# A change to a kernel

A Trainium2 kernel in raw Bass. Each change is traced through the code before it is run; then its result is given, and at the end why.

## The inputs

From the reference program:

~~~python
D_MODEL = 1024
BATCH = 1
SEQ = 1024
DEPTH = 1
N_BRANCH = 4
BW = 256
EPS = 1e-6
RWKV_HEADS = 4
RWKV_HEAD = BW // RWKV_HEADS
RWKV_DECAY_LORA = 64
RWKV_A_LORA = 64
RWKV_SHIFT_WIDTH = 3 * BW + RWKV_DECAY_LORA + RWKV_A_LORA
RWKV_LN_EPS = 64e-5
HGRN_HEADS = 4
HGRN_EXPAND = BW // HGRN_HEADS
HGRN_VHEAD = BW // HGRN_HEADS
HGRN_CHUNK = 64
RET_HEADS = 4
RET_VHEAD = BW // RET_HEADS
RET_QKHEAD = RET_VHEAD // 2
RET_QK = RET_HEADS * RET_QKHEAD
RET_CHUNK = 128
ROPE_BASE = 10000.0
LRU_BLOCKS = 4
LRU_BLOCK = BW // LRU_BLOCKS
CONV_WIDTH = 4
LRU_C = 8.0
IN_SPLITS = (
    BW, BW, BW, RWKV_DECAY_LORA, RWKV_A_LORA, BW,
    BW, BW, BW, BW,
    RET_QK, RET_QK, BW, BW,
    BW, BW,
    N_BRANCH * D_MODEL,
)
IN_WIDTH = sum(IN_SPLITS)
kernel_name = "hybrid_rwkv7_hgrn2_retnet_rglru_trunk"
~~~

The reference program's inputs, by name, type and shape:

~~~text
x: float32 [1, 1024, 1024]
c: float32 [1, 1024]
norm_g: float32 [1, 1024]
w_mod: float32 [1, 1024, 3072]
b_mod: float32 [1, 3072]
w_in: float32 [1, 1024, 7552]
rwkv_mu: float32 [1, 896]
rwkv_w0: float32 [1, 256]
rwkv_w2: float32 [1, 64, 256]
rwkv_a0: float32 [1, 256]
rwkv_a2: float32 [1, 64, 256]
rwkv_kk: float32 [1, 256]
rwkv_ka: float32 [1, 256]
rwkv_rk: float32 [1, 256]
rwkv_ln_g: float32 [1, 256]
rwkv_ln_b: float32 [1, 256]
hgrn_lb: float32 [1, 256]
hgrn_norm_g: float32 [1, 256]
ret_norm_g: float32 [1, 256]
lru_conv_w: float32 [1, 4, 256]
lru_conv_b: float32 [1, 256]
lru_wa: float32 [1, 4, 64, 64]
lru_ba: float32 [1, 256]
lru_wx: float32 [1, 4, 64, 64]
lru_bx: float32 [1, 256]
lru_lam: float32 [1, 256]
w_branch: float32 [1, 4, 256, 1024]
w_out: float32 [1, 1024, 1024]
final_g: float32 [1024]
~~~

## The kernel

This version passes the check below. Parts that the changes do not touch are left out, as marked.

~~~python
from contextlib import ExitStack
import numpy as np
import concourse.bass as bass
from concourse import mybir
F32 = mybir.dt.float32
F32R = mybir.dt.float32r
ACT = mybir.ActivationFunctionType
ALU = mybir.AluOpType
P = 128
T = 1024
D = 1024
BW = 256
KT = D // P
HALF = 512
NT = T // P
# ... lines 16 to 22 left out
BQ, BF, BI, BG = 9, 11, 13, 15
CQ, CK, CV, CG = 17, 18, 19, 21
DX, DG = 23, 25
MG = 27
# ... lines 27 to 43 left out
BULK_D = [DX, DX + 1, DG, DG + 1]
BULK_A = [AR, AR + 1, AK, AK + 1, AV, AV + 1, AWA]
BULK_C = [CQ, CK, CV, CV + 1, CG, CG + 1]
# ... lines 47 to 49 left out
MERGE_TILES = [(b, m) for b in MERGE_BRANCHES for m in range(D // P)]
BULK = (BULK_D + BULK_A + BULK_C + [MG + 8 * b + m for b, m in MERGE_TILES[:16]] + BULK_B1 + BULK_B2
        + [MG + 8 * b + m for b, m in MERGE_TILES[16:]])
BULK_AT = {ct: n for n, ct in enumerate(BULK)}
Y_SLOT = {3: 2, 2: 6, 0: 2, 1: 10}
MERGED = 16
def build(nc, ins, out_d):
    x_d, w_mod_d, w_in_d, w_branch_d, w_out_d = (ins[n] for n in ("x", "w_mod", "w_in", "w_branch", "w_out"))
    with ExitStack() as ctx:
        def sb(name, shape, dt=F32):
            return ctx.enter_context(nc.sbuf_tensor(name, shape, dt))
        def sem(name):
            return ctx.enter_context(nc.semaphore(name))
        counts = {}
        def after(s):
            counts[s.name] = counts.get(s.name, 0) + 1
            return counts[s.name]
        s_params_landed = sem("params_landed")
        s_x_landed = [sem(f"x_landed{i}") for i in range(8)]
# ... lines 69 to 71 left out
        s_w_landed = [sem(f"w_landed{i}") for i in range(2)]
# ... lines 73 to 84 stand in the diff
        s_xn_ready = sem("xn_ready")
# ... lines 86 to 88 left out
        s_mod_read = sem("mod_read")
# ... lines 90 to 94 left out
        s_squares = sem("squares")
        s_head_sums = sem("head_sums")
        s_roots = sem("roots")
# ... lines 98 to 149 left out
        s_cond_ready = sem("cond_ready")
# ... lines 151 to 157 stand in the diff
        s_lb_exp = sem("lb_exp")
# ... lines 159 to 161 left out
        s_lru_q_ready = sem("lru_q_ready")
# ... lines 163 to 173 stand in the diff
        s_lb_ready = sem("lb_ready")
# ... lines 175 to 186 left out
        s_h_rms = sem("h_rms")
# ... lines 188 to 193 stand in the diff
        w_hi = [sb(f"w_hi{i}", [P, 4, P], F32R) for i in range(2)]
# ... lines 195 to 204 left out
        def slot(i):
            return slots[:, i, :]
        def pair(i):
            return slots[:, i:i + 2, :]
        def pc(name, j=0):
            a = PCOL[name][0] + j
            return par[:, a:a + 1]
# ... lines 212 to 220 left out
        cond, ssq, rs, gs, sh = (small[:, a:a + 8] for a in (0, 8, 16, 24, 32))
        sp8, omlb, lball = small[:, 40:42], small[:, 42:44], small[:, 44:46]
        sc1, sc2, sc3, sc4 = (small[:, a:a + 2] for a in (46, 48, 50, 52))
# ... lines 224 to 228 left out
        hn_f32 = [st(HALF * i, HALF) for i in range(4)]
        scratch = st(2048, T)
# ... lines 231 to 237 left out
        Ep = st(0, 260).rearrange("p (g t) -> p g t", t=65)
# ... lines 239 to 269 left out
        block = ctx.enter_context(nc.Block())
# ... lines 271 to 283 stand in the diff
                    if bi >= 1:
                        sp.wait_ge(s_w_lo_ready, 2 * bi + p - 1)
                    src = w_in_d[0, p * 512:(p + 1) * 512, ct * P:(ct + 1) * P]
                    sp.dma_start(w_raw[p][:, :, :], src.rearrange("(k p) c -> p k c", p=P)).then_inc(
                        s_w_landed[p], 16)
                if ct >= MG:
                    b, m = MERGE_TILES[merge]
                    if merge >= 2:
                        sp.wait_ge(s_br_done, 2 * (merge - 1))
                    src = w_branch_d[0, b, :, m * P:(m + 1) * P]
                    sp.dma_start(w_branch[merge % 2][:, :, :], src.rearrange("(k p) c -> p k c", p=P)).then_inc(
                        s_w_branch_landed[merge % 2], 16)
                    merge += 1
        @block.gpsimd
# ... lines 298 to 303 stand in the diff
                        if p == 0:
                            pool.wait_ge(s_w_first_used, bi)
                        else:
                            pool.wait_ge(s_proj_done, 2 * bi)
                    nc.gpsimd.tensor_copy(w_hi[p][:, :, :], w_raw[p][:, :, :]).then_inc(s_w_hi_ready, 1)
                    pool.wait_ge(s_w_hi_ready, after(s_w_hi_ready))
                    nc.gpsimd.tensor_tensor(w_lo[p][:, :, :], w_raw[p][:, :, :],
                                            w_hi[p][:, :, :].bitcast(F32), ALU.subtract).then_inc(s_w_lo_ready, 1)
# ... lines 312 to 318 stand in the diff
                    ct = BULK[bi]
                    banks = (0, 1) if bi % 2 == 0 else (2, 3)
                    if state["after_merge"]:
                        pe.wait_ge(s_merged, 2 * state["merge"])
                        pe.wait_ge(s_evac, 2 * bi)
                        state["after_merge"] = False
# ... lines 325 to 339 stand in the diff
                                t0 = (4 * n + i4) * P
                                for k4 in range(4):
                                    k = 4 * p + k4
                                    for q, (h, w) in enumerate(((hn_hi, w_hi), (hn_lo, w_hi), (hn_hi, w_lo))):
                                        last = mm(o, h[:, k, t0:t0 + P], w[p][:, k4, :],
                                                  start=(p == 0 and i4 == 0 and k4 == 0 and q == 0),
# ... lines 346 to 377 stand in the diff
                if mi:
                    pe.wait_ge(s_merged, 2 * mi - 1 + n)
                for k in range(2):
                    last = mm(bank[2 + n][:, :], w_branch[mi % 2][:, k, :], slot(y + k)[:, n * HALF:(n + 1) * HALF],
                              start=(k == 0), stop=(k == 1))
                last.then_inc(s_br_done, 1)
                if n == 1:
                    state["merge"] += 1
                    state["after_merge"] = True
            pe.wait_ge(s_tables_landed, TAB_DMAS)
            for u in range(16):
# ... lines 389 to 394 stand in the diff
                    last = pe.transpose(bank[4 + u % 4][:, i4 * P:(i4 + 1) * P],
                                        slot(MERGED + 4 * n + i4)[:, k * P:(k + 1) * P], ident)
                last.then_inc(s_xn_turned, 1)
                if u == 3:
                    pe.wait_ge(s_mod_acc, 8)
                    pe.wait_ge(s_ones_ready, 1)
# ... lines 401 to 408 stand in the diff
                for g in range(2):
                    for n in range(2):
                        q = 4 + 2 * g + n
                        pe.wait_ge(s_hn_f32_ready, 16)
                        if j:
# ... lines 414 to 420 stand in the diff
                    for n in range(2):
# ... lines 422 to 424 left out
                            pe.wait_ge(s_gates_ready, 8 + 2 * g + n + 1)
# ... lines 426 to 432 stand in the diff
                    for n in range(2):
                        mm(bank[4 + 2 * j + n][:, :], blockones,
# ... lines 435 to 447 stand in the diff
                    i = 4 * n + i4
# ... lines 449 to 459 left out
            for i in range(NT):
# ... lines 461 to 474 left out
                                  skip_group_check=True)
# ... lines 476 to 482 stand in the diff
            def rwkv_products(i):
                ts = slice(i * P, (i + 1) * P)
# ... lines 485 to 495 left out
                turn(bank[5][:, 384:512], k_end[:, 2:4, :]).then_inc(s_a_tm2_done, 1)
                for par in range(2):
                    r = slice(64 * par, 64 * par + 64)
                    for a, src in enumerate((b_hat, k_hat)):
                        for j in range(2):
                            for c in range(2):
# ... lines 502 to 508 stand in the diff
                    for j in range(2):
# ... lines 510 to 513 left out
            def each(f):
                for h in range(4):
                    for c in range(2):
                        last = f(h, slice(64 * c, 64 * c + 64), c)
                return last
            def rwkv_inverse(i):
# ... lines 520 to 542 stand in the diff
# ... lines 543 to 553 left out
                for h in range(4):
                    r = slice(64 * (h % 2), 64 * (h % 2) + 64)
# ... lines 556 to 562 stand in the diff
                    hc = slice(h * C, (h + 1) * C)
# ... lines 564 to 567 left out
                for h in range(4):
                    r = slice(64 * (h % 2), 64 * (h % 2) + 64)
                    hc = slice(h * C, (h + 1) * C)
                    o = bank[5][r, (h // 2) * C:(h // 2 + 1) * C]
                    mm(o, tm2[rc, hc], u_sb[rc, hc], start=True, stop=False, skip_group_check=True)
# ... lines 573 to 579 stand in the diff
# ... lines 580 to 599 left out
            for i in range(NT):
# ... lines 601 to 608 left out
                for hh in range(2):
                    r = slice(64 * hh, 64 * hh + 64)
                    for j in range(2):
# ... lines 612 to 617 left out
                        for l in range(NLOW):
                            for nb in range(4):
# ... lines 620 to 622 left out
                                else:
                                    cs = slice(i * P + 32 * nb, i * P + 32 * nb + 32)
                                    lhs, rhs = slot(12 + j)[r, cs], slot(0 + j)[r, cs]
                                c0 = j * 192 + l * 32
# ... lines 627 to 634 stand in the diff
                    j, r = h // 2, slice(64 * (h % 2), 64 * (h % 2) + 64)
                    hc = slice(64 * h, 64 * h + 64)
# ... lines 637 to 643 left out
                for h in range(4):
                    j, r = h // 2, slice(64 * (h % 2), 64 * (h % 2) + 64)
# ... lines 646 to 658 stand in the diff
            for n in range(2):
                mm(bank[4 + n][:, :], st(2048, P), slot(3)[:, n * HALF:(n + 1) * HALF], start=True, stop=True).then_inc(s_gate_done, 1)
# ... lines 661 to 674 left out
        def _(act):
# ... lines 676 to 680 left out
            for g, name in enumerate(("lru_wa", "lru_wx")):
                for q in range(4):
                    j, r = q // 2, slice(64 * (q % 2), 64 * (q % 2) + 64)
                    act.dma_start(lru_w[r, 2 * g + j, r], ins[name][0, q, :, :]).then_inc(s_lru_w_landed, 16)
# ... lines 685 to 703 stand in the diff
                act.wait_ge(s_hn_hi_ready, after(s_hn_hi_ready))
            act.wait_ge(s_lam_abs, 1)
            nc.scalar.activation(sc2, sc1, ACT.Exp, scale=-1.0).then_inc(s_lam_exp, 1)
# ... lines 707 to 710 left out
            state = {"bi": 0, "merge": 0}
            def evac(count):
                for _ in range(count):
                    bi = state["bi"]
                    ct = BULK[bi]
                    banks = (0, 1) if bi % 2 == 0 else (2, 3)
                    for n in range(2):
                        act.wait_ge(s_proj_done, 2 * bi + n + 1)
                        src = bank[banks[n]][:, :]
                        if ct in TIME_MAJOR:
                            s0, j = TIME_MAJOR[ct]
                            dst = pair(s0).rearrange("p a t -> p (a t)").rearrange("p (i c) -> p i c", i=NT)
                            nc.scalar.activation(dst[:, 4 * n:4 * n + 4, j * P:(j + 1) * P],
                                                 src.rearrange("p (i c) -> p i c", c=P), ACT.Copy).then_inc(s_evac, 1)
                            act.wait_ge(s_evac, after(s_evac))
                        else:
                            nc.scalar.activation(slot(PROJ[ct])[:, halves(n)], src,
                                                 ACT.Silu if ct in GATED else ACT.Copy).then_inc(s_evac, 1)
                            act.wait_ge(s_evac, after(s_evac))
                    state["bi"] += 1
            def merge_gate():
                bi, mi = state["bi"], state["merge"]
                for n in range(2):
                    act.wait_ge(s_proj_done, 2 * bi + n + 1)
                    if mi:
                        act.wait_ge(s_merged, 2 * (mi - 1) + n + 1)
                    nc.scalar.activation(sig[n], bank[n][:, :], ACT.Sigmoid).then_inc(s_evac, 1)
                    act.wait_ge(s_evac, after(s_evac))
                state["bi"] += 1
                state["merge"] += 1
            act.wait_ge(s_mod_read, 2)
            evac(4)
            for j in range(2):
                for g, bias in enumerate(("ba", "bx")):
                    for n in range(2):
                        act.wait_ge(s_gates_done, 4 * j + 2 * g + n + 1)
                        dst = slot(j) if g == 0 else slot(14 + j)
                        nc.scalar.activation(dst[:, halves(n)], bank[4 + 2 * g + n][:, :], ACT.Sigmoid,
                                             bias=pc(bias, j)).then_inc(s_gates_ready, 1)
# ... lines 750 to 756 left out
            for j in range(2):
                act.wait_ge(s_lru_q_ready, j + 1)
                nc.scalar.activation(slot(6 + j), slot(6 + j), ACT.Sqrt, scale=2.0).then_inc(s_lru_mult, 1)
                act.wait_ge(s_lru_mult, after(s_lru_mult))
            evac(7)
# ... lines 762 to 767 stand in the diff
                    for n in range(2):
                        act.wait_ge(s_gates_done, 8 + 4 * j + 2 * g + n + 1)
                        dst = slot(j) if g == 0 else slot(14 + j)
                        nc.scalar.activation(dst[:, halves(n)], bank[4 + 2 * g + n][:, :], ACT.Sigmoid,
                                             bias=pc(bias, j)).then_inc(s_gates_ready, 1)
                        act.wait_ge(s_gates_ready, after(s_gates_ready))
            for j in range(2):
# ... lines 775 to 781 stand in the diff
                    nc.scalar.activation(slot(18 + j)[:, halves(n)], bank[4 + 2 * j + n][:, :], ACT.Sqrt)\
                        .then_inc(s_roots, 1)
# ... lines 784 to 792 stand in the diff
                                     bank[4 + n][:, :].rearrange("p (i c) -> p i c", c=P), ACT.Copy)\
                    .then_inc(s_kz_tm_ready, 1)
                act.wait_ge(s_kz_tm_ready, after(s_kz_tm_ready))
            for i in range(NT):
                act.wait_ge(s_ret_o_done, i + 1)
                nc.scalar.activation(pair(18)[:, :, i * P:(i + 1) * P],
                                     bank[7][:, 0:256].rearrange("p (j t) -> p j t", j=2), ACT.Copy)\
                    .then_inc(s_ret_o_ready, 1)
# ... lines 801 to 825 stand in the diff
                if i:
                    act.wait_ge(s_a_y_done, 4 * i)
# ... lines 828 to 833 stand in the diff
                act.wait_ge(s_a_tm2_done, i + 1)
                nc.scalar.activation(tm2, bank[5][:, :], ACT.Copy).then_inc(s_a_tm_ready, 1)
# ... lines 836 to 838 left out
                nc.scalar.activation(p_sb, bank[4][:, 0:256], ACT.Copy).then_inc(s_a_p_ready, 1)
# ... lines 840 to 846 left out
# ... lines 847 to 862 stand in the diff
            for j in range(2):
                nc.scalar.activation(slot(12 + j), slot(4 + j), ACT.Sigmoid, scale=-1.0).then_inc(s_b_k_sig, 1)
# ... lines 865 to 867 left out
            for j in range(2):
                act.wait_ge(s_b_f_ready, j + 1)
# ... lines 870 to 879 stand in the diff
# ... lines 880 to 885 left out
                if i + 1 < NT:
# ... lines 887 to 904 stand in the diff
                act.dma_start(slot(XR[i]), x_d[0, i * P:(i + 1) * P, :]).then_inc(s_xr_landed[i], 16)
            for tt in range(NT):
# ... lines 907 to 922 left out
        def _(dve):
# ... lines 924 to 932 left out
            nc.vector.tensor_tensor(sc1, lam, sc3, MAX).then_inc(s_lam_abs, 1)
            dve.wait_ge(s_lam_abs, after(s_lam_abs))
            lb = pcs("lb")
# ... lines 936 to 942 stand in the diff
# ... lines 943 to 952 left out
            nc.vector.tensor_tensor(sh, bank[0][:, 0:8], b_mod[:, 0:8], ADD).then_inc(s_mod_read, 1)
            dve.wait_ge(s_mod_read, after(s_mod_read))
            nc.vector.scalar_tensor_tensor(out=gs, in0=bank[0][:, 8:16], scalar=1.0, in1=b_mod[:, 8:16],
                                           op0=ADD, op1=ADD).then_inc(s_mod_read, 1)
            dve.wait_ge(s_mod_read, after(s_mod_read))
            nc.vector.tensor_tensor(gs, gs, pcs("norm_g"), MUL).then_inc(s_vector_step, 1)
            dve.wait_ge(s_vector_step, after(s_vector_step))
# ... lines 960 to 977 stand in the diff
            nc.vector.reciprocal(sc1, sc1).then_inc(s_vector_step, 1)
            dve.wait_ge(s_vector_step, after(s_vector_step))
            nc.vector.tensor_tensor(sc1, sc1, sc2, MUL).then_inc(s_vector_step, 1)
            dve.wait_ge(s_vector_step, after(s_vector_step))
            nc.vector.tensor_tensor(sc2, sc1, sc1, MUL).then_inc(s_vector_step, 1)
# ... lines 983 to 1141 left out
            def normed(o, tmp, turn, gain, g, final):
                for j in range(2):
                    dve.wait_ge(s_roots, 4 * turn + 2 * j + 2)
                    nc.vector.reciprocal(slot(tmp + j), slot(tmp + j)).then_inc(s_vector_step, 1)
                    dve.wait_ge(s_vector_step, after(s_vector_step))
                    nc.vector.tensor_tensor(slot(o + j), slot(o + j), slot(tmp + j), MUL).then_inc(s_vector_step, 1)
                    dve.wait_ge(s_vector_step, after(s_vector_step))
# ... lines 1149 to 1160 stand in the diff
                b, m = MERGE_TILES[mi]
                bi = BULK_AT[MG + 8 * b + m]
                for n in range(2):
                    dve.wait_ge(s_evac, 2 * bi + n + 1)
                    dve.wait_ge(s_br_done, 2 * mi + n + 1)
                    o = slot(MERGED + m)[:, halves(n)]
                    if mi < 8:
                        nc.vector.tensor_tensor(o, sig[n], bank[2 + n][:, :], MUL).then_inc(s_merged, 1)
                        dve.wait_ge(s_merged, after(s_merged))
                    else:
                        nc.vector.tensor_tensor(sig[n], sig[n], bank[2 + n][:, :], MUL).then_inc(s_vector_step, 1)
                        dve.wait_ge(s_vector_step, after(s_vector_step))
                        nc.vector.tensor_tensor(o, o, sig[n], ADD).then_inc(s_merged, 1)
                        dve.wait_ge(s_merged, after(s_merged))
                state["merge"] += 1
            nc.vector.memset(G, 0.0).then_inc(s_a_g_zero, 1)
            dve.wait_ge(s_a_g_zero, after(s_a_g_zero))
            def prep(i):
# ... lines 1179 to 1198 left out
                dve.wait_ge(s_vector_step, after(s_vector_step))
# ... lines 1200 to 1205 stand in the diff
                    dve.wait_ge(s_a_m_done, 2 * i + par + 1)
# ... lines 1207 to 1336 left out
                dve.wait_ge(s_b_d_ready, after(s_b_d_ready))
# ... lines 1338 to 1345 stand in the diff
                    kk = k.rearrange("p j (n s) -> p j n s", s=2 * hl)
# ... lines 1347 to 1362 left out
            for i in range(NT):
# ... lines 1364 to 1404 left out
                merge()
            normed(6, 12, 3, "hgrn_g", 10, s_y_ready[1])
            nc.vector.memset(st(2048, P), 1.0).then_inc(s_ones2_ready, 1)
            dve.wait_ge(s_ones2_ready, after(s_ones2_ready))
            for k in range(KT):
                dve.wait_ge(s_w_mod_landed[k % 4], 32 + 16 * (k // 4 + 1))
                if k == 0:
                    nc.vector.tensor_scalar(slot(3), slot(XR[0]), cond[:, 0:1], None, MUL).then_inc(s_gate_acc, 1)
                    dve.wait_ge(s_gate_acc, after(s_gate_acc))
                else:
                    nc.vector.scalar_tensor_tensor(out=slot(3), in0=slot(XR[k % 4]),
                                                   scalar=cond[:, k:k + 1], in1=slot(3), op0=MUL, op1=ADD)\
                        .then_inc(s_gate_acc, 1)
                    dve.wait_ge(s_gate_acc, after(s_gate_acc))
            for _ in range(8):
                merge()
            dve.wait_ge(s_b_gate_landed, 16)
            for n in range(2):
# ... lines 1423 to 1427 left out
            for i in range(NT):
                dve.wait_ge(s_xr_landed[i % 4], 16 * (i // 4 + 1))
                for n in range(2):
                    dve.wait_ge(s_out_done, 2 * i + n + 1)
                    tmp = fin_tmp[:, halves(n)]
# ... lines 1433 to 1467 left out
    ks, qs = p[:, None] % 32, np.arange(32)[None]
# ... lines 1469 to 1508 left out
    ins = {n[3:]: nc.dram_tensor(n, v.shape, F32, kind="ExternalInput").ap() for n, v in arrays.items()}
# ... lines 1510 to 1513 left out
~~~

## The check

Each version is built for the chip and then run in the instruction-level simulator with its race detector on. The run must end, and the outputs must be finite and agree with the reference within bounds. A version can fail by a data race, a semaphore race, a deadlock, NaN or inf, wrong values, a read of memory that it has not written, or a refusal by the build. The simulator fills memory that was never written with NaN and refuses most reads of bytes that still belong to an earlier tile.

## Change 1, to the kernel above

~~~diff
--- before.py
+++ after.py
@@ -73,12 +73,14 @@
         s_br_done = sem("br_done")
         s_w_branch_landed = [sem(f"w_branch_landed{i}") for i in range(2)]
         s_lru_w_zero = sem("lru_w_zero")
+        s_hn_hi_ready = sem("hn_hi_ready")
+        s_hn_odd_ready = sem("hn_odd_ready")
         s_w_first_used = sem("w_first_used")
         s_proj_done = sem("proj_done")
         s_w_hi_ready = sem("w_hi_ready")
         s_merged = sem("merged")
         s_evac = sem("evac")
-        s_hn_lo_ready = sem("hn_lo_ready")
+        s_hn_even_ready = sem("hn_even_ready")
         s_y_ready = [sem(f"y_ready{i}") for i in range(4)]
         s_tables_landed = sem("tables_landed")
         s_hn_f32_ready = sem("hn_f32_ready")
@@ -151,7 +153,6 @@
         s_x_squares = sem("x_squares")
         s_x_rms = sem("x_rms")
         s_rs_ready = sem("rs_ready")
-        s_hn_hi_ready = sem("hn_hi_ready")
         s_lam_abs = sem("lam_abs")
         s_lam_exp = sem("lam_exp")
         s_lb_shifted = sem("lb_shifted")
@@ -163,11 +164,10 @@
         s_lru_mult = sem("lru_mult")
         s_a_mixed = sem("a_mixed")
         s_a_kk_ready = sem("a_kk_ready")
+        s_cos_landed = sem("cos_landed")
+        s_sin_landed = sem("sin_landed")
         s_a_b_ready = sem("a_b_ready")
-        s_cos_landed = sem("cos_landed")
-        s_a_norms_used = sem("a_norms_used")
-        s_sin_landed = sem("sin_landed")
-        s_c_out_ready = sem("c_out_ready")
+        s_a_starts_ready = sem("a_starts_ready")
         s_a_e_ready = sem("a_e_ready")
         s_a_y_part = sem("a_y_part")
         s_a_centred = sem("a_centred")
@@ -188,6 +188,7 @@
         s_out_ready = sem("out_ready")
         s_stored = [sem(f"stored{i}") for i in range(4)]
         s_vector_step = sem("vector_step")
+        s_a_norms_used = sem("a_norms_used")
         hn_hi = sb("hn_hi", [P, KT, T], F32R)
         hn_lo = sb("hn_lo", [P, KT, T], F32R)
         w_raw = [sb(f"w_raw{i}", [P, 4, P]) for i in range(2)]
@@ -271,13 +272,15 @@
         @block.sync
         def _(sp):
             sp.dma_start(par[:, :], ins["params"]).then_inc(s_params_landed, 16)
-            for i in range(NT):
+            for i in range(NT // 2):
                 sp.dma_start(slot(MERGED + i), x_d[0, i * P:(i + 1) * P, :]).then_inc(s_x_landed[i], 16)
             for k in range(KT):
                 if k >= 4:
                     sp.wait_ge(s_mod_acc, k - 3)
                 sp.dma_start(w_mod[k % 4], w_mod_d[0, k * P:(k + 1) * P, 0:2 * D]).then_inc(
                     s_w_mod_landed[k % 4], 16)
+            for i in range(NT // 2, NT):
+                sp.dma_start(slot(MERGED + i), x_d[0, i * P:(i + 1) * P, :]).then_inc(s_x_landed[i], 16)
             merge = 0
             for bi, ct in enumerate(BULK):
                 for p in range(2):
@@ -298,6 +301,11 @@
         def _(pool):
             nc.gpsimd.memset(lru_w[:, :, :], 0.0).then_inc(s_lru_w_zero, 1)
             for bi in range(len(BULK)):
+                if bi == 1:
+                    for u in range(1, 16, 2):
+                        o = (slice(None), u % 8, slice((u // 8) * HALF, (u // 8 + 1) * HALF))
+                        pool.wait_ge(s_hn_hi_ready, u + 1)
+                        nc.gpsimd.tensor_tensor(hn_lo[o], hn_f32[u % 4], hn_hi[o].bitcast(F32), ALU.subtract).then_inc(s_hn_odd_ready, 1)
                 for p in range(2):
                     pool.wait_ge(s_w_landed[p], 16 * (bi + 1))
                     if bi >= 1:
@@ -312,7 +320,7 @@
         @block.tensor
         def _(pe):
             mm = pe.matmul
-            state = {"bi": 0, "merge": 0, "after_merge": False}
+            state = {"bi": 0, "merge": 0, "piece": 0, "after_merge": False}
             def project(count):
                 for _ in range(count):
                     bi = state["bi"]
@@ -325,15 +333,16 @@
                     elif bi >= 2:
                         pe.wait_ge(s_evac, 2 * bi - 2)
                     stream(bi, ct, banks)
-            def stream(bi, ct, banks, parts=(0, 1, 2, 3)):
+            def stream(bi, ct, banks, parts=(0, 1, 2, 3), ks=(0, 1, 2, 3)):
                 for p in range(2):
                     for n in range(2):
                         if 2 * p + n not in parts:
                             continue
-                        if n == 0:
+                        if (n == 0 or bi == 0) and 0 in ks:
                             pe.wait_ge(s_w_lo_ready, 2 * bi + p + 1)
                         if bi == 0:
-                            pe.wait_ge(s_hn_lo_ready, 8 * n + 4 * (p + 1))
+                            pe.wait_ge(s_hn_even_ready, 4 * n + 2 * (p + 1))
+                            pe.wait_ge(s_hn_odd_ready, 4 * n + 2 * (p + 1))
                         if ct in TIME_MAJOR:
                             for i4 in range(4):
                                 o = bank[banks[n]][:, i4 * P:(i4 + 1) * P]
@@ -346,32 +355,38 @@
                                                   stop=(p == 1 and k4 == 3 and q == 2), skip_group_check=True)
                         else:
                             o = bank[banks[n]][:, :]
-                            for k4 in range(4):
+                            for k4 in ks:
                                 k = 4 * p + k4
                                 for q, (h, w) in enumerate(((hn_hi, w_hi), (hn_lo, w_hi), (hn_hi, w_lo))):
                                     last = mm(o, w[p][:, k4, :], h[:, k, n * HALF:(n + 1) * HALF],
                                               start=(p == 0 and k4 == 0 and q == 0),
                                               stop=(p == 1 and k4 == 3 and q == 2))
+                        if 3 not in ks:
+                            continue
                         if p == 1:
                             last.then_inc(s_proj_done, 1)
                         elif n == 1:
                             last.then_inc(s_w_first_used, 1)
-                if 3 in parts:
+                if 3 in parts and 3 in ks:
                     state["bi"] += 1
             def project_part(part):
                 bi = state["bi"]
                 if part == 0:
                     pe.wait_ge(s_evac, 2 * bi - 2)
                 stream(bi, BULK[bi], (0, 1) if bi % 2 == 0 else (2, 3), (part,))
-            def merge_part(part):
+            def fill(count):
+                for _ in range(count):
+                    merge_piece(state["piece"] % 10)
+                    state["piece"] += 1
+            def merge_piece(piece):
                 bi, mi = state["bi"], state["merge"]
-                if part < 4:
-                    if part == 0:
+                if piece < 8:
+                    if piece == 0:
                         pe.wait_ge(s_evac, 2 * bi)
-                    stream(bi, BULK[bi], (0, 1), (part,))
+                    stream(bi, BULK[bi], (0, 1), (piece // 2,), (0, 1) if piece % 2 == 0 else (2, 3))
                     return
                 b, m = MERGE_TILES[mi]
-                n, y = part - 4, Y_SLOT[b]
+                n, y = piece - 8, Y_SLOT[b]
                 if n == 0:
                     pe.wait_ge(s_w_branch_landed[mi % 2], 16 * (mi // 2 + 1))
                     pe.wait_ge(s_y_ready[b], 2)
@@ -389,6 +404,9 @@
                 n, k = u // 8, u % 8
                 if u >= 4:
                     pe.wait_ge(s_hn_f32_ready, u - 3)
+                if u == 12:
+                    stream(0, BULK[0], (0, 1), (0,))
+                    stream(0, BULK[0], (0, 1), (2,))
                 if k == 0:
                     pe.wait_ge(s_xn_ready, 4 * (n + 1))
                 for i4 in range(4):
@@ -401,8 +419,10 @@
                     for m in range(16):
                         last = mm(bank[0][:, m:m + 1], acc[:, m * P:(m + 1) * P], ones, start=True, stop=True)
                     last.then_inc(s_mod_done, 1)
-            pe.wait_ge(s_mod_read, 2)
-            project(4)
+                    pe.wait_ge(s_mod_read, 2)
+            stream(0, BULK[0], (0, 1), (1,))
+            stream(0, BULK[0], (0, 1), (3,))
+            project(3)
             pe.wait_ge(s_lru_w_landed, 128)
             for j in range(2):
                 pe.wait_ge(s_conv_ready, j + 1)
@@ -414,7 +434,7 @@
                             pe.wait_ge(s_gates_ready, 2 * g + n + 1)
                         mm(bank[q][:, :], lru_w[:, 2 * g + j, :], slot(4 + j)[:, n * HALF:(n + 1) * HALF],
                            start=True, stop=True).then_inc(s_gates_done, 1)
-            project(7)
+            project(8)
             pe.wait_ge(s_a_tanh, 1)
             for j in range(2):
                 for g in range(2):
@@ -426,7 +446,7 @@
                         r = slice(64 * g, 64 * g + 64)
                         mm(bank[4 + 2 * g + n][:, :], wa2[r, j * P:(j + 1) * P],
                            slot(16)[r, n * HALF:(n + 1) * HALF], start=True, stop=True).then_inc(s_gates_done, 1)
-            project(2)
+            project(1)
             def head_sums(src, turn):
                 for j in range(2):
                     pe.wait_ge(s_squares, 2 * turn + j + 1)
@@ -435,13 +455,14 @@
                            slot(src + j)[:, n * HALF:(n + 1) * HALF], start=True, stop=True).then_inc(s_head_sums, 1)
             pe.wait_ge(s_gates_ready, 16)
             head_sums(18, 0)
-            project(2)
+            project(1)
             pe.wait_ge(s_roots, 4)
             for q in range(2):
                 for n in range(2):
                     pe.wait_ge(s_evac, 2 * (BULK_AT[CK] + 1))
                     mm(bank[4 + 2 * q + n][:, :], tb("perm"), slot(20 + q)[:, n * HALF:(n + 1) * HALF],
                        start=True, stop=True).then_inc(s_rot_done, 1)
+            project(1)
             pe.wait_ge(s_kz_ready, 1)
             for n in range(2):
                 for i4 in range(4):
@@ -476,7 +497,9 @@
                 last.then_inc(s_ret_o_done, 1)
                 if i + 1 < NT:
                     pe.wait_ge(s_ret_r_ready, i + 2)
+            fill(2)
             head_sums(16, 1)
+            fill(2)
             pe.wait_ge(s_roots, 8)
             def turn(o, src):
                 return pe.transpose(o, src, ident)
@@ -502,7 +525,7 @@
                                 last = mm(bank[6 + par][64 * c:64 * c + 64, (2 * a + j) * P:(2 * a + j + 1) * P],
                                           src[r, 2 * j + c, :], a_r[r, 2 * j + c, :, :], start=True, stop=True)
                     last.then_inc(s_a_m_done, 1)
-                merge_part(0)
+                fill(2 if i else 0)
                 pe.wait_ge(s_a_tm_ready, 2 * i + 2)
                 for par in range(2):
                     r = slice(64 * par, 64 * par + 64)
@@ -520,23 +543,24 @@
                 for l in range(1, 6):
                     pe.wait_ge(s_a_x_ready, 6 * i + l)
                     each(lambda h, r, c: mm(bank[5][r, h * C:(h + 1) * C], m13(h)[r, 0:C], xx[r, 0, h, :], start=True, stop=True)).then_inc(s_a_v_done, 1)
-                    merge_part(l)
+                    fill(1 if i or l > 1 else 0)
                     pe.wait_ge(s_a_v_ready, 5 * i + l)
                     if l < 5:
                         each(lambda h, r, c: mm(bank[6][r, h * C:(h + 1) * C], xx[r, 1, h, :], v_lev[r, h, :],
                                                 start=True, stop=True))
                     each(lambda h, r, c: mm(bank[6][r, 256 + h * C:256 + (h + 1) * C], v_lev[r, h, :], xx[r, 1, h, :], start=True, stop=True)).then_inc(s_a_dx_done, 1)
+                    fill(1 if i or l > 1 else 0)
                 each(lambda h, r, c: mm(bank[4][r, h * C:(h + 1) * C], m24(h)[r, 0:C], tm1[r, h * C:(h + 1) * C], start=True, stop=True)).then_inc(s_a_p_done, 1)
                 pe.wait_ge(s_a_x_ready, 6 * i + 6)
                 each(lambda h, r, c: mm(bank[6 + c][64 * (h % 2):64 * (h % 2) + 64, (h // 2) * C:(h // 2 + 1) * C], tm1[r, 256 + h * C:256 + (h + 1) * C], xx[r, 1, h, :], start=True, stop=True)).then_inc(s_a_w_done, 1)
-                merge_part(0)
+                fill(1)
                 pe.wait_ge(s_a_p_ready, i + 1)
                 each(lambda h, r, c: mm(bank[5][r, h * C:(h + 1) * C], xx[r, 1, h, :], p_sb[r, h * C:(h + 1) * C], start=True, stop=True)).then_inc(s_a_u_done, 1)
             def rwkv_chunk(i, c):
                 n = 2 * i + c
                 rc = slice(64 * c, 64 * c + 64)
                 if c == 0:
-                    merge_part(1)
+                    fill(1)
                 pe.wait_ge(s_a_w_ready, 2 * i + 2)
                 pe.wait_ge(s_a_u_ready, i + 1)
                 if n:
@@ -556,7 +580,7 @@
                     last = mm(bank[4][r, (h // 2) * C:(h // 2 + 1) * C], G[r, (h // 2) * C:(h // 2 + 1) * C],
                               a_r[r, 2 * (h // 2) + c, 1, :], start=True, stop=True)
                 last.then_inc(s_a_y_done, 1)
-                merge_part(2 + 2 * c)
+                fill(1)
                 pe.wait_ge(s_a_sa_ready, 2 * n + 2)
                 for h in range(4):
                     r = slice(64 * (h % 2), 64 * (h % 2) + 64)
@@ -573,7 +597,7 @@
                     last = mm(o, tm2[rc, 256 + h * C:256 + (h + 1) * C], tm1[rc, hc], start=False, stop=True,
                               skip_group_check=True)
                 last.then_inc(s_a_gnew_done, 1)
-                merge_part(3 + 2 * c)
+                fill(1 if c == 0 else 3)
             for i in range(NT):
                 rwkv_products(i)
                 rwkv_inverse(i)
@@ -627,8 +651,7 @@
                                 last = mm(bank[4 + hh][32 * nb:32 * nb + 32, c0:c0 + 32], lhs, rhs, start=True,
                                           stop=True, tile_position=(64 * hh, 32 * nb))
                     last.then_inc(s_b_scores_done, 1)
-                merge_part(0)
-                merge_part(1)
+                fill(4)
                 pe.wait_ge(s_b_p_ready, i + 1)
                 pe.wait_ge(s_b_s_ready, 2 * i + 1)
                 for h in range(4):
@@ -646,13 +669,10 @@
                     hc = slice(64 * h, 64 * h + 64)
                     last = mm(bank[6][r, 384 + j * 64:448 + j * 64], ke_tm[:, hc], v_b[:, i, hc], start=True, stop=True)
                 last.then_inc(s_b_snew_done, 1)
-                for part in range(2, 6):
-                    merge_part(part)
+                fill(6 if i + 1 < NT else 3)
             pe.wait_ge(s_b_s_ready, 17)
             head_sums(12, 3)
-            for _ in range(8):
-                for part in range(6):
-                    merge_part(part)
+            fill(83)
             pe.wait_ge(s_gate_acc, 8)
             pe.wait_ge(s_roots, 16)
             pe.wait_ge(s_ones2_ready, 1)
@@ -685,19 +705,29 @@
             act.wait_ge(s_params_landed, 16)
             nc.scalar.activation(cond, pcs("c"), ACT.Silu).then_inc(s_cond_ready, 1)
             act.wait_ge(s_cond_ready, after(s_cond_ready))
-            for i in range(NT):
-                act.wait_ge(s_x_landed[i], 16)
-                nc.scalar.activation(scratch, slot(MERGED + i), ACT.Square, accum_out=ssq[:, i:i + 1])\
-                    .then_inc(s_x_squares, 1)
-                act.wait_ge(s_x_squares, after(s_x_squares))
-            nc.scalar.activation(rs, ssq, ACT.Sqrt, scale=1.0 / D, bias=pc("eps")).then_inc(s_x_rms, 1)
-            act.wait_ge(s_x_rms, after(s_x_rms))
-            act.wait_ge(s_rs_ready, 1)
-            for i in range(NT):
-                nc.scalar.activation(slot(MERGED + i), slot(MERGED + i), ACT.Copy, scale=rs[:, i:i + 1])\
-                    .then_inc(s_xn_ready, 1)
-                act.wait_ge(s_xn_ready, after(s_xn_ready))
+            def squares_of_x(n):
+                for i in range(4 * n, 4 * n + 4):
+                    act.wait_ge(s_x_landed[i], 16)
+                    nc.scalar.activation(scratch, slot(MERGED + i), ACT.Square, accum_out=ssq[:, i:i + 1])\
+                        .then_inc(s_x_squares, 1)
+                    act.wait_ge(s_x_squares, after(s_x_squares))
+                half = slice(4 * n, 4 * n + 4)
+                nc.scalar.activation(rs[:, half], ssq[:, half], ACT.Sqrt, scale=1.0 / D, bias=pc("eps"))\
+                    .then_inc(s_x_rms, 1)
+                act.wait_ge(s_x_rms, after(s_x_rms))
+            def normalise_x(n):
+                act.wait_ge(s_rs_ready, n + 1)
+                for i in range(4 * n, 4 * n + 4):
+                    nc.scalar.activation(slot(MERGED + i), slot(MERGED + i), ACT.Copy, scale=rs[:, i:i + 1])\
+                        .then_inc(s_xn_ready, 1)
+                    act.wait_ge(s_xn_ready, after(s_xn_ready))
+            squares_of_x(0)
+            normalise_x(0)
             for u in range(16):
+                if u == 4:
+                    squares_of_x(1)
+                if u == 8:
+                    normalise_x(1)
                 n, k = u // 8, u % 8
                 act.wait_ge(s_hn_f32_ready, u + 1)
                 nc.scalar.activation(hn_hi[:, k, halves(n)], hn_f32[u % 4], ACT.Copy).then_inc(s_hn_hi_ready, 1)
@@ -762,6 +792,7 @@
             act.wait_ge(s_a_mixed, 7)
             nc.scalar.activation(slot(16)[0:64, :], slot(16)[0:64, :], ACT.Tanh).then_inc(s_a_tanh, 1)
             act.wait_ge(s_a_tanh, after(s_a_tanh))
+            evac(1)
             act.wait_ge(s_y_ready[3], 2)
             for j in range(2):
                 for g, bias in enumerate(("w0", "a0")):
@@ -775,7 +806,9 @@
                 act.wait_ge(s_a_kk_ready, j + 1)
                 nc.scalar.activation(slot(18 + j), slot(4 + j), ACT.Square).then_inc(s_squares, 1)
                 act.wait_ge(s_squares, after(s_squares))
-            evac(2)
+            act.dma_start(slot(16), ins["cos"]).then_inc(s_cos_landed, 16)
+            act.dma_start(slot(17), ins["sin"]).then_inc(s_sin_landed, 16)
+            evac(1)
             for j in range(2):
                 for n in range(2):
                     act.wait_ge(s_head_sums, 2 * j + n + 1)
@@ -784,9 +817,6 @@
                     act.wait_ge(s_roots, after(s_roots))
             act.wait_ge(s_a_b_ready, 2)
             evac(2)
-            act.dma_start(slot(16), ins["cos"]).then_inc(s_cos_landed, 16)
-            act.wait_ge(s_a_norms_used, 2)
-            act.dma_start(slot(17), ins["sin"]).then_inc(s_sin_landed, 16)
             for n in range(2):
                 act.wait_ge(s_kz_turned, n + 1)
                 nc.scalar.activation(kz_tm[:, 4 * n:4 * n + 4, :],
@@ -801,25 +831,24 @@
                 act.wait_ge(s_ret_o_ready, after(s_ret_o_ready))
                 if i % 4 == 3:
                     evac(1)
-            def square_and_root(src, tmp, turn, scale, eps):
+            def squares(src, tmp):
                 for j in range(2):
                     nc.scalar.activation(slot(tmp + j), slot(src + j), ACT.Square).then_inc(s_squares, 1)
                     act.wait_ge(s_squares, after(s_squares))
+            def roots(tmp, turn, scale, eps):
                 for j in range(2):
                     act.wait_ge(s_head_sums, 4 * turn + 2 * j + 2)
                     for n in range(2):
                         nc.scalar.activation(slot(tmp + j)[:, halves(n)], bank[4 + 2 * j + n][:, :],
                                              ACT.Sqrt, scale=scale, bias=pc(eps)).then_inc(s_roots, 1)
                         act.wait_ge(s_roots, after(s_roots))
-            square_and_root(18, 16, 1, 1.0 / 64, "eps")
-            for i in range(NT):
+            def decays(i):
                 ts = slice(i * P, (i + 1) * P)
                 b4 = pair(0)[:, :, ts].rearrange("p j (c t) -> p j c t", t=C)
                 if i:
                     act.wait_ge(s_a_g_ready, 4 * i)
                 else:
-                    act.wait_ge(s_a_b_ready, 2)
-                    act.wait_ge(s_c_out_ready, 2)
+                    act.wait_ge(s_a_starts_ready, 1)
                 nc.scalar.activation(Ep.rearrange("p (j c) t -> p j c t", c=2)[:, :, :, 1:65], b4, ACT.Exp)\
                     .then_inc(s_a_e_ready, 1)
                 act.wait_ge(s_a_e_ready, after(s_a_e_ready))
@@ -828,6 +857,10 @@
                 nc.scalar.activation(Em.rearrange("p (j c) t -> p j c t", c=2), b4, ACT.Exp, scale=-1.0)\
                     .then_inc(s_a_e_ready, 1)
                 act.wait_ge(s_a_e_ready, after(s_a_e_ready))
+            squares(18, 16)
+            decays(0)
+            roots(16, 1, 1.0 / 64, "eps")
+            for i in range(NT):
                 act.wait_ge(s_a_tm1_done, i + 1)
                 nc.scalar.activation(tm1, bank[4][:, :], ACT.Copy).then_inc(s_a_tm_ready, 1)
                 act.wait_ge(s_a_tm_ready, after(s_a_tm_ready))
@@ -847,16 +880,18 @@
                 nc.scalar.activation(u_sb, bank[5][:, 0:256], ACT.Copy).then_inc(s_a_u_ready, 1)
                 act.wait_ge(s_a_u_ready, after(s_a_u_ready))
                 for c in range(2):
-                    if c == 1:
-                        merge_gate()
                     act.wait_ge(s_a_y_done, 4 * i + 2 * c + 1)
                     nc.scalar.activation(pair(4)[:, :, i * P + c * C:i * P + (c + 1) * C],
                                          bank[4][:, 0:P].rearrange("p (j t) -> p j t", j=2), ACT.Copy)\
                         .then_inc(s_a_y_part, 1)
                     act.wait_ge(s_a_y_part, after(s_a_y_part))
+                if i + 1 < NT:
+                    decays(i + 1)
+                merge_gate()
             evac(4)
             act.wait_ge(s_a_centred, 4)
-            square_and_root(4, 6, 2, 1.0 / 64, "ln_eps")
+            squares(4, 6)
+            roots(6, 2, 1.0 / 64, "ln_eps")
             act.wait_ge(s_lb_ready, 1)
             act.wait_ge(s_y_ready[0], 2)
             evac(2)
@@ -870,10 +905,10 @@
                 nc.scalar.activation(slot(4 + j), slot(4 + j), ACT.Ln).then_inc(s_b_lnf, 1)
                 act.wait_ge(s_b_lnf, after(s_b_lnf))
             act.dma_start(reset, ins["reset128"]).then_inc(s_reset128_landed, 16)
-            evac(4)
             act.wait_ge(s_b_d_ready, 1)
             nc.scalar.activation(dz[:, :, :, :], dz[:, :, :, :], ACT.Exp).then_inc(s_b_e_ready, 1)
             act.wait_ge(s_b_e_ready, after(s_b_e_ready))
+            evac(4)
             for i in range(NT):
                 act.wait_ge(s_b_scores_done, 2 * i + 1)
                 nc.scalar.activation(ke_tm, bank[6][:, 0:256], ACT.Copy).then_inc(s_b_ke_ready, 1)
@@ -887,18 +922,21 @@
                     act.wait_ge(s_b_d_ready, i + 2)
                     nc.scalar.activation(dz[:, :, :, :], dz[:, :, :, :], ACT.Exp).then_inc(s_b_e_ready, 1)
                     act.wait_ge(s_b_e_ready, after(s_b_e_ready))
-                merge_gate()
-            square_and_root(6, 12, 3, 1.0 / 64, "eps")
+                    merge_gate()
+            squares(6, 12)
+            merge_gate()
+            roots(12, 3, 1.0 / 64, "eps")
             act.wait_ge(s_y_ready[1], 2)
             act.dma_start(slot(2), ins["b_gate"].partition_broadcast(P)).then_inc(s_b_gate_landed, 16)
             act.dma_start(final_g, ins["final_g"].partition_broadcast(P)).then_inc(s_final_g_landed, 16)
             for k in range(KT):
                 if k >= 4:
                     act.wait_ge(s_gate_acc, k - 3)
+                    merge_gate()
                 act.dma_start(slot(XR[k % 4]), w_mod_d[0, k * P:(k + 1) * P, 2 * D:3 * D]).then_inc(
                     s_w_mod_landed[k % 4], 16)
                 act.dma_start(slot(OUT_W[k]), w_out_d[0, k * P:(k + 1) * P, :]).then_inc(s_x_landed[k], 16)
-            for _ in range(8):
+            for _ in range(4):
                 merge_gate()
             for i in range(4):
                 act.wait_ge(s_gate_acc, 8)
@@ -936,7 +974,7 @@
             nc.vector.tensor_tensor(sc4, lb, lb, SUB).then_inc(s_lb_shifted, 1)
             dve.wait_ge(s_lb_shifted, after(s_lb_shifted))
             dve.wait_ge(s_x_rms, 1)
-            nc.vector.reciprocal(rs, rs).then_inc(s_rs_ready, 1)
+            nc.vector.reciprocal(rs[:, 0:4], rs[:, 0:4]).then_inc(s_rs_ready, 1)
             dve.wait_ge(s_rs_ready, after(s_rs_ready))
             dve.wait_ge(s_cond_ready, 1)
             for k in range(KT):
@@ -960,18 +998,24 @@
             for u in range(17):
                 if u < 16:
                     dve.wait_ge(s_xn_turned, u + 1)
-                    if u >= 4:
-                        dve.wait_ge(s_hn_lo_ready, u - 3)
+                    if u == 8:
+                        dve.wait_ge(s_x_rms, 2)
+                        nc.vector.reciprocal(rs[:, 4:8], rs[:, 4:8]).then_inc(s_rs_ready, 1)
+                        dve.wait_ge(s_rs_ready, after(s_rs_ready))
+                    if u >= 4 and u % 2 == 0:
+                        dve.wait_ge(s_hn_even_ready, (u - 4) // 2 + 1)
+                    elif u >= 4:
+                        dve.wait_ge(s_hn_odd_ready, (u - 4) // 2 + 1)
                     nc.vector.tensor_scalar(hn_f32[u % 4], bank[4 + u % 4][:, :], gs[:, u % 8:u % 8 + 1],
                                             sh[:, u % 8:u % 8 + 1], MUL, ADD).then_inc(s_hn_f32_ready, 1)
                     dve.wait_ge(s_hn_f32_ready, after(s_hn_f32_ready))
-                if u >= 1:
+                if u % 2 == 1:
                     v = u - 1
                     dve.wait_ge(s_hn_hi_ready, v + 1)
                     o = (slice(None), v % 8, halves(v // 8))
                     nc.vector.tensor_tensor(hn_lo[o], hn_f32[v % 4], hn_hi[o].bitcast(F32), SUB)\
-                        .then_inc(s_hn_lo_ready, 1)
-                    dve.wait_ge(s_hn_lo_ready, after(s_hn_lo_ready))
+                        .then_inc(s_hn_even_ready, 1)
+                    dve.wait_ge(s_hn_even_ready, after(s_hn_even_ready))
             dve.wait_ge(s_lam_exp, 1)
             nc.vector.tensor_scalar(sc1, sc2, 2.0, None, ADD).then_inc(s_vector_step, 1)
             dve.wait_ge(s_vector_step, after(s_vector_step))
@@ -1149,12 +1193,8 @@
                     nc.vector.scalar_tensor_tensor(out=slot(g + j), in0=slot(o + j), scalar=pc(gain, j),
                                                    in1=slot(g + j), op0=MUL, op1=MUL).then_inc(final, 1)
                     dve.wait_ge(final, after(final))
-            dve.wait_ge(s_evac, 2 * (BULK_AT[CG] + 2))
-            normed(18, 16, 1, "ret_g", 6, s_y_ready[2])
-            nc.vector.memset(sc1, 0.0).then_inc(s_c_out_ready, 1)
-            dve.wait_ge(s_c_out_ready, after(s_c_out_ready))
-            nc.vector.memset(Ep[:, :, 0:1], 1.0).then_inc(s_c_out_ready, 1)
-            dve.wait_ge(s_c_out_ready, after(s_c_out_ready))
+            nc.vector.memset(Ep[:, :, 0:1], 1.0).then_inc(s_a_starts_ready, 1)
+            dve.wait_ge(s_a_starts_ready, after(s_a_starts_ready))
             state = {"merge": 0}
             def merge():
                 mi = state["merge"]
@@ -1200,6 +1240,8 @@
                 nc.vector.tensor_tensor(k_end, k_hat, e_end, MUL).then_inc(s_a_ends_ready, 1)
                 dve.wait_ge(s_a_ends_ready, after(s_a_ends_ready))
             prep(0)
+            dve.wait_ge(s_evac, 2 * (BULK_AT[CG] + 2))
+            normed(18, 16, 1, "ret_g", 6, s_y_ready[2])
             for i in range(NT):
                 m_b = tb("m_rwkv").unsqueeze(1).to_broadcast([P, 4, P])
                 for par in range(2):
@@ -1338,8 +1380,6 @@
             def decayed(i):
                 tsl = slice(i * P, (i + 1) * P)
                 dve.wait_ge(s_b_e_ready, i + 1)
-                if i == 0:
-                    dve.wait_ge(s_evac, 2 * (BULK_AT[BG] + 2))
                 q, k = pair(0)[:, :, tsl], pair(12)[:, :, tsl]
                 for li, hl in enumerate(LEVELS):
                     zz = dz[:, li, :, :].rearrange("p j (n s) -> p j n s", s=2 * hl)
~~~

### Trace

1. The diff, hunk by hunk.
 - Semaphores: `s_hn_lo_ready` and `s_c_out_ready` go. `s_hn_even_ready`, `s_hn_odd_ready` and `s_a_starts_ready` come; others only move.
 - SP loads x tiles 0..3, then w_mod, then x tiles 4..7 (slots 20..23).
 - Pool computes the odd `hn_lo` tiles at `bi == 1`.
 - PE `stream` gains `ks`. Ten-piece `merge_piece`/`fill` replaces the six-part `merge_part`.
 - PE transpose loop: projection 0 is split around u=12, and the `s_mod_read` wait moves to u=3. Projection counts are rearranged and fills redistributed.
 - ACT: x squares, roots and scaling come in two halves, the first before the u loop, the second at u=4 and u=8. Evac and merge_gate placement changes, cos/sin loads move, and `decays`, `squares` and `roots` are split out.
 - DVE: reciprocal of `rs[:, 0:4]` first, `rs[:, 4:8]` at u=8. It computes only even `hn_lo` tiles. `Ep` memset stays before `prep(0)`, the retention norm moves after it, and a wait in `decayed` goes.

2. x loads. SP issues tiles 0..3 to slots 16..19, then eight w_mod loads. For k=4 it waits `s_mod_acc` 1; for k=7, 4. Does DVE need x tiles 4..7 before producing those counts? Its path to the accumulation is `s_x_rms` 1, the reciprocal of columns 0..3, then `s_cond_ready`. ACT supplies `s_x_rms` 1 after only `s_x_landed[0..3]`. SP therefore gets through, and tiles 4..7 land later on their own semaphores, each awaited at 16. No cycle here.

3. First half on ACT. `squares_of_x(0)` brings `s_x_squares` to 4 and `s_x_rms` to 1. `normalise_x(0)` waits `s_rs_ready` 1, which DVE gives after `rs[:, 0:4]`. Four scalings follow, so `s_xn_ready` is 4. The initial half reads only columns 0..3 of `ssq` and `rs`, all just written.

4. PE, u=0..7. At u=0, `pe.wait_ge(s_xn_ready, 4 * (n + 1))` asks for 4, which is met. The slots read are `MERGED + 4 * n + i4` = 16..19. Each u ends with `last.then_inc(s_xn_turned, 1)`. At u=3 PE waits `s_mod_acc` 8, multiplies into bank 0, then waits `s_mod_read` 2. DVE computes the shift and gain from bank 0 before its own u loop, so `s_mod_read` reaches 2 with no need of PE at u=4. From u=4, PE waits `s_hn_f32_ready` 1, and so on, which DVE u=0 supplies.

5. `hn_f32` reuse. At DVE u=4 the buffer is `hn_f32[0]`, last read for tile 0. The wait is `s_hn_even_ready` 1, and that increment followed `s_hn_hi_ready` 1, so both readers are done. At u=5 the wait is `s_hn_odd_ready` 1, from Pool's tile 1, itself after `s_hn_hi_ready` 2. At u=7, `(7-4)//2+1` = 2, matching tile 3. Could Pool be unable to reach its odd loop? It needs only the two halves of bi=0 weights, which need only SP's loads. SP reaches them after w_mod and x tiles. For bi=1 SP waits `s_w_lo_ready` 1 and 2, also independent of the odd loop. This handoff closes. The Pool operands are SBUF only, legal for an engine barred from PSUM.

6. Scratch reuse. `squares_of_x(1)` at ACT u=4 writes `st(2048, T)`, columns 2048..3071, while `hn_f32` covers 0..2047. The line placing `acc` is left out. ACT is there after `s_hn_f32_ready` 4, hence after DVE's `s_mod_read` work, so an overlap with `acc` would still be ordered. It waits `s_x_landed[4..7]` and makes `s_x_rms` 2.

7. The second half at u=8, each engine in turn.
 - ACT has finished u=7. Its line `if u == 8: normalise_x(1)` starts with `act.wait_ge(s_rs_ready, n + 1)`, so it waits for 2. `s_xn_ready` stays at 4.
 - PE reaches u=8: n=1, k=0. It passes `s_hn_f32_ready` 5, then waits `s_xn_ready` for 4*(1+1) = 8. Its transposes of slots 20..23 and their `s_xn_turned` increment come after that. `s_xn_turned` is 8.
 - DVE finishes u=7, including even tile 6. At u=8 its first line is `dve.wait_ge(s_xn_turned, u + 1)`, that is 9. Only below it stand `dve.wait_ge(s_x_rms, 2)` and `nc.vector.reciprocal(rs[:, 4:8], rs[:, 4:8]).then_inc(s_rs_ready, 1)`.

8. Can any other increment open this? The printed `s_rs_ready` increments are the first reciprocal and the one below DVE's blocked wait. The printed `s_xn_ready` increments are inside `normalise_x`: four are spent and four are behind `s_rs_ready` 2. The printed `s_xn_turned` increment is once per u, so u=0..7 gives 8. Pool can finish odd tile 7 but never touches these three. SP touches none either. DVE waits for PE's ninth turn, PE for ACT's fifth to eighth scalings, and ACT for DVE's second reciprocal. The cycle is closed whatever the timing.

9. Could the loop be entered with slack, as at u=4? At u=4 PE only waits for f32 tile 0, four steps behind. At u=8, k=0 adds a wait on the complete second x half, so there is no slack on that edge. The instruction streams do not pass their own waits, and the reciprocal stands after one. The suspicion is therefore the failure.

10. Remaining places, briefly. The split projection 0 at u=12 would need even 2 and odd 2 for part 0, then even 4 and odd 4 for part 2: tiles 0..7, all produced before it. `merge_piece` counts for i=0 in the inverse and products are 0 + 6 + 1, with l=1 skipped: l=2..5 contribute 8, then 1 more, then 1, 1, 1, 1, 3 in the two chunks (the second chunk has c=1, giving 1 and 3). With the four fills around `head_sums(16, 1)` that is 4 + 8 + 1 + 7 = 20 pieces, two tiles. Here the second chunk's piece order matters.

11. Correction to step 10. The stray "6 + 1" there is wrong. The sum per chunk is c=0: 1+1+1 = 3, c=1: 1+3 = 4, so 7, and the total for i=0 is 4 + 8 + 1 + 7 = 20. The later i give 2 + 10 + 1 + 7 = 20 as well. ACT has one `merge_gate` per i printed, and the other part of that loop is in left-out lines, so this balance is not decided by what is printed. None of it is reached before u=8.

12. Weighing. Up to the stall, the new shared accesses include the Pool reads of `hn_f32` and the halved `rs`, both ordered by the waits in steps 3 and 5. No race or invalid read is met earlier. The three-way wait among DVE, PE and ACT at u=8 holds on every schedule. The forecast is a run that cannot proceed past the first eight transposed tiles.

Verdict before the run: it deadlocks (chance of passing: 2 in 100).

### Result

The version deadlocked.

~~~text
DeadlockException: Deadlock detected!
simulate(): machine quiescent with 45 timeline(s) still parked — deadlock:
  core 0 I-1037: parked on SemWait { wait: SyncWait { sync_type: semaphore, id: 135, ant_name: Some("xn_ready"), wait_mode: sem_ge_imm, wait_value: Some(8), wait_reg: None }, receive_overhead_ns: 29 }
  core 0 I-389: parked on SemWait 
~~~

## Trying a fix

Step 7 found it: `xn_ready` parked at 8 is PE, while DVE's second reciprocal stands behind `s_xn_turned` 9. The rest is cut. The same slip: ACT's k=5 gate needs `s_merged` 49, but DVE merges tile 24 only after all `s_gate_acc`, whose k=5 needs ACT's later load.

~~~diff
--- before.py
+++ after.py
@@ -998,9 +998,9 @@
             for u in range(17):
                 if u < 16:
-                    dve.wait_ge(s_xn_turned, u + 1)
                     if u == 8:
                         dve.wait_ge(s_x_rms, 2)
                         nc.vector.reciprocal(rs[:, 4:8], rs[:, 4:8]).then_inc(s_rs_ready, 1)
                         dve.wait_ge(s_rs_ready, after(s_rs_ready))
+                    dve.wait_ge(s_xn_turned, u + 1)
                     if u >= 4 and u % 2 == 0:
                         dve.wait_ge(s_hn_even_ready, (u - 4) // 2 + 1)
@@ -1457,5 +1457,7 @@
                         .then_inc(s_gate_acc, 1)
                     dve.wait_ge(s_gate_acc, after(s_gate_acc))
-            for _ in range(8):
+                if k >= 4:
+                    merge()
+            for _ in range(4):
                 merge()
             dve.wait_ge(s_b_gate_landed, 16)
~~~

ACT gives `s_x_rms` 2 at u=4, so the reciprocal no longer needs PE's ninth turn. Four merges move between the gate accumulations, and 4 + 4 keeps the total of 8; each merge needs only a gate that ACT has already issued. The remaining risk is a hidden fault in the early cos and sin loads, the dropped wait in `decayed`, or the rearranged fills, all of which rest partly on left-out lines. Chance of passing: 68 in 100.

The patched version passed the check.

The patched version passed, so the run bears out both moves together; it tested neither hunk alone, and it was not run on a chip. The patch cures the fault. The forecast says each merge "needs only a gate"; it also waits for PE through `s_br_done`, so DVE's later accumulations now stand behind PE's branch products. Only three of the four moved merges stand between accumulations; the one at k=7 follows the last. The number 49 counts gates in left-out lines. Another place was ACT's new `merge_gate()` calls, at the cost of that part.

## Why change 1 failed

A queue does not pass its own wait, so a step behind a wait cannot help to meet it. Before the change all eight scalings on ACT followed one reciprocal, which stood ahead of DVE's u loop.

The second rule is the same one between partners: when one queue makes a later load wait for a merge, the queue that merges must not hold that merge behind work that needs the load. Before the change ACT issued all its w_mod loads ahead of the last eight gates, just as DVE finished all accumulations ahead of the last eight merges.

A chip would hang too, since the Trainium skill's page "Debugging Trainium Hangs" lists unsatisfiable semaphore waits as a cause.

The trace in hindsight. The trace's forecast was right; steps 7 and 8 decided it and hold. Step 10's "0 + 6 + 1" is false, as step 11 noted: after the products' 0, the inverse gives 8 + 1 and the chunks 7, so with four earlier fills the sum is 20. Step 10's "all produced before it" is too strong: at u=12 PE has waited only for `s_hn_f32_ready` 9, and Pool may not yet have finished odd tiles 5 and 7. PE's waits for `s_hn_odd_ready` in `stream` order those reads, and Pool needs nothing from PE's u=12 to finish them. Step 10's "Remaining places" omits the `s_gate_acc` loop, where ACT's new `merge_gate()` calls and DVE's unchanged order form a second cycle. The failing run stopped before reaching it, and the patched version removes both. Step 6 on `acc` and step 11 on the merge balance rested on left-out lines; the patched version's pass shows no fault there.

To carry over. When work done once is split into halves inside interleaved loops, check on every engine that the step producing the second half stands before any wait that needs that half. Do the same wherever one queue gains steps that its partner still performs later.
